# Reworked start of the kernel: four first projections accumulated together in the prologue from a repacked weight array

A Trainium2 kernel in Tile, reviewed for correctness before it was run.

## The reference

~~~python
import jax, jax.numpy as jnp
from jax import lax
import numpy as np
D_MODEL = 2048
BATCH = 1
SEQ = 512
DEPTH = 1
HEAD_DIM = 64
ATT_WIDTH = 1024
RWKV_WIDTH = 1024
MIX_WIDTH = ATT_WIDTH + RWKV_WIDTH
N_ATT_HEADS = ATT_WIDTH // HEAD_DIM
N_RWKV_HEADS = RWKV_WIDTH // HEAD_DIM
DIL_PATTERNS = ((128, 1), (512, 4), (2048, 16))
ATT_BLOCK = 128
ROPE_THETA = 10000.0
DECAY_LORA = 64
AAA_LORA = 64
GATE_LORA = 160
NORM_EPS = 1e-5
LNX_EPS = 64e-5
SHIFT_WIDTH = 3 * RWKV_WIDTH + DECAY_LORA + AAA_LORA + GATE_LORA
IN_WIDTH = 4 * ATT_WIDTH + SHIFT_WIDTH + RWKV_WIDTH
kernel_name = 'hymba_rwkv7_dilated_attention_hybrid'
def rms_norm(x, g):
    xf = x.astype(jnp.float32)
    y = xf * lax.rsqrt(jnp.mean(xf * xf, axis=-1, keepdims=True) + NORM_EPS)
    return (y * g.astype(jnp.float32)).astype(x.dtype)
def apply_rope(t, pos):
    inv_freq = ROPE_THETA ** (-jnp.arange(0, HEAD_DIM, 2, dtype=jnp.float32) / HEAD_DIM)
    ang = pos.astype(jnp.float32)[:, None] * inv_freq[None, :]
    cos = jnp.cos(ang)[None, :, None, :]
    sin = jnp.sin(ang)[None, :, None, :]
    t = t.astype(jnp.float32)
    t1, t2 = t[..., : HEAD_DIM // 2], t[..., HEAD_DIM // 2:]
    return jnp.concatenate([t1 * cos - t2 * sin, t2 * cos + t1 * sin], axis=-1)
def dilated_window_attention(q, k, v, dilation, n_back):
    B, S, H, Dh = q.shape
    L = S // dilation
    nb = -(-L // ATT_BLOCK)
    Lp = nb * ATT_BLOCK
    def to_classes(t):
        t = t.reshape(B, L, dilation, H, Dh).transpose(0, 2, 3, 1, 4)
        return jnp.pad(t, ((0, 0), (0, 0), (0, 0), (0, Lp - L), (0, 0)))
    def windows(t):
        t = jnp.pad(t, ((0, 0), (0, 0), (0, 0), (ATT_BLOCK, 0), (0, 0)))
        t = t.reshape(B, dilation, H, nb + 1, ATT_BLOCK, Dh)
        return jnp.concatenate([t[:, :, :, :-1], t[:, :, :, 1:]], axis=4)
    qb = to_classes(q).reshape(B, dilation, H, nb, ATT_BLOCK, Dh)
    kw = windows(to_classes(k))
    vw = windows(to_classes(v))
    s = jnp.einsum('bdhnqc,bdhnkc->bdhnqk', qb, kw)
    qi = jnp.arange(ATT_BLOCK)[:, None]
    ki = jnp.arange(2 * ATT_BLOCK)[None, :]
    rel = ATT_BLOCK + qi - ki
    band = (rel >= 0) & (rel <= n_back)
    blk = jnp.arange(nb)[:, None, None]
    valid = band[None] & ((blk > 0) | (ki[None] >= ATT_BLOCK))
    s = jnp.where(valid, s, -jnp.inf)
    m = jnp.max(s, axis=-1, keepdims=True)
    p = jnp.exp(s - m)
    den = jnp.sum(p, axis=-1)
    o = jnp.einsum('bdhnqk,bdhnkc->bdhnqc', p, vw) / den[..., None]
    lse = m[..., 0] + jnp.log(den)
    o = o.reshape(B, dilation, H, Lp, Dh)[:, :, :, :L].transpose(0, 3, 1, 2, 4).reshape(B, S, H, Dh)
    lse = lse.reshape(B, dilation, H, Lp)[:, :, :, :L].transpose(0, 3, 1, 2).reshape(B, S, H)
    return o, lse
def dilated_mixture_attention(q, k, v, pos):
    B, S, _ = q.shape
    q = apply_rope(q.reshape(B, S, N_ATT_HEADS, HEAD_DIM), pos) * (HEAD_DIM ** -0.5)
    k = apply_rope(k.reshape(B, S, N_ATT_HEADS, HEAD_DIM), pos)
    v = v.reshape(B, S, N_ATT_HEADS, HEAD_DIM)
    outs, lses = [], []
    for window, dilation in DIL_PATTERNS:
        o, lse = dilated_window_attention(q, k, v, dilation, window // dilation)
        outs.append(o)
        lses.append(lse)
    wts = jax.nn.softmax(jnp.stack(lses), axis=0)
    o = jnp.einsum('pbsh,pbshc->bshc', wts, jnp.stack(outs))
    return o.reshape(B, S, ATT_WIDTH)
def rwkv7_recurrence(r, w, k, v, a, b):
    B, S, H, N = r.shape
    def step(state, inp):
        r_t, w_t, k_t, v_t, a_t, b_t = inp
        sa = jnp.einsum('bhij,bhj->bhi', state, a_t)
        state = (state * w_t[:, :, None, :] + sa[..., None] * b_t[:, :, None, :]
                 + v_t[..., None] * k_t[:, :, None, :])
        y = jnp.einsum('bhij,bhj->bhi', state, r_t)
        return state, y
    xs = tuple(t.transpose(1, 0, 2, 3) for t in (r, w, k, v, a, b))
    init = jnp.zeros((B, H, N, N), jnp.float32)
    _, y = lax.scan(step, init, xs)
    return y.transpose(1, 0, 2, 3)
def rwkv7_time_mix(u, z, mu, w0, w2, a0, a2, g2, k_k, k_a, r_k, lnx_g, lnx_b):
    B, S, _ = u.shape
    R = RWKV_WIDTH
    u_prev = jnp.pad(u, ((0, 0), (1, 0), (0, 0)))[:, :S]
    u = u + (u_prev - u) * mu
    r, k, v, wl, al, gl = jnp.split(
        u, [R, 2 * R, 3 * R, 3 * R + DECAY_LORA, 3 * R + DECAY_LORA + AAA_LORA], axis=-1)
    w_log = -jax.nn.softplus(-(w0 + jnp.matmul(jnp.tanh(wl), w2))) - 0.5
    decay = jnp.exp(-jnp.exp(w_log))
    a = jax.nn.sigmoid(a0 + jnp.matmul(al, a2))
    g = jnp.matmul(jax.nn.sigmoid(gl), g2)
    def heads(t):
        return t.reshape(B, S, N_RWKV_HEADS, HEAD_DIM)
    kk = heads(k * k_k)
    kk = kk / jnp.maximum(jnp.sqrt(jnp.sum(kk * kk, axis=-1, keepdims=True)), 1e-12)
    k = k * (1.0 + (a - 1.0) * k_a)
    rh, kh, vh, ah = heads(r), heads(k), heads(v), heads(a)
    y = rwkv7_recurrence(rh, heads(decay), kh, vh, -kk, kk * ah)
    mean = jnp.mean(y, axis=-1, keepdims=True)
    var = jnp.mean(jnp.square(y - mean), axis=-1, keepdims=True)
    y = ((y - mean) * lax.rsqrt(var + LNX_EPS)).reshape(B, S, R) * lnx_g + lnx_b
    bonus = (jnp.sum(rh * kh * r_k, axis=-1, keepdims=True) * vh).reshape(B, S, R)
    return (y + bonus) * g * jax.nn.silu(z)
def setup_inputs(seed: int = 0) -> dict:
    key = jax.random.key(seed)
    ks = jax.random.split(key, 16)
    f32 = jnp.float32
    R = RWKV_WIDTH
    x = jax.random.normal(ks[0], (BATCH, SEQ, D_MODEL), f32)
    norm_g = 1.0 + 0.02 * jax.random.normal(ks[1], (DEPTH, D_MODEL), f32)
    w_in = jax.random.normal(ks[2], (DEPTH, D_MODEL, IN_WIDTH), f32) * D_MODEL ** -0.5
    shift_mu = jax.random.uniform(ks[3], (DEPTH, SHIFT_WIDTH), f32)
    w0 = jnp.linspace(-6.0, -1.0, R, dtype=f32)[None, :] + 0.1 * jax.random.normal(ks[4], (DEPTH, R), f32)
    w2 = jax.random.normal(ks[5], (DEPTH, DECAY_LORA, R), f32) * (0.1 * DECAY_LORA ** -0.5)
    a0 = 0.1 * jax.random.normal(ks[6], (DEPTH, R), f32)
    a2 = jax.random.normal(ks[7], (DEPTH, AAA_LORA, R), f32) * (0.5 * AAA_LORA ** -0.5)
    g2 = jax.random.normal(ks[8], (DEPTH, GATE_LORA, R), f32) * GATE_LORA ** -0.5
    k_k = 0.85 + 0.02 * jax.random.normal(ks[9], (DEPTH, R), f32)
    k_a = 1.0 + 0.02 * jax.random.normal(ks[10], (DEPTH, R), f32)
    r_k = -0.04 + 0.05 * jax.random.normal(ks[11], (DEPTH, N_RWKV_HEADS, HEAD_DIM), f32)
    lnx_g = 1.0 + 0.02 * jax.random.normal(ks[12], (DEPTH, R), f32)
    lnx_b = 0.02 * jax.random.normal(ks[13], (DEPTH, R), f32)
    w_out = jax.random.normal(ks[14], (DEPTH, MIX_WIDTH, D_MODEL), f32) * MIX_WIDTH ** -0.5
    final_g = 1.0 + 0.02 * jax.random.normal(ks[15], (D_MODEL,), f32)
    return {'x': x, 'norm_g': norm_g, 'w_in': w_in, 'shift_mu': shift_mu, 'w0': w0,
            'w2': w2, 'a0': a0, 'a2': a2, 'g2': g2, 'k_k': k_k, 'k_a': k_a, 'r_k': r_k,
            'lnx_g': lnx_g, 'lnx_b': lnx_b, 'w_out': w_out, 'final_g': final_g}
def reference(x, norm_g, w_in, shift_mu, w0, w2, a0, a2, g2, k_k, k_a, r_k,
              lnx_g, lnx_b, w_out, final_g):
    B, S, _ = x.shape
    pos = jnp.arange(S, dtype=jnp.int32)
    A = ATT_WIDTH
    splits = [A, 2 * A, 3 * A, 4 * A, 4 * A + SHIFT_WIDTH]
    for l in range(DEPTH):
        h = rms_norm(x, norm_g[l])
        proj = jnp.matmul(h, w_in[l]).astype(jnp.float32)
        q, k, v, z_att, u_shift, z_rwkv = jnp.split(proj, splits, axis=-1)
        att = dilated_mixture_attention(q, k, v, pos) * jax.nn.silu(z_att)
        rwk = rwkv7_time_mix(u_shift, z_rwkv, shift_mu[l], w0[l], w2[l], a0[l], a2[l],
                             g2[l], k_k[l], k_a[l], r_k[l], lnx_g[l], lnx_b[l])
        mix = jnp.concatenate([att, rwk], axis=-1).astype(x.dtype)
        x = x + jnp.matmul(mix, w_out[l])
    return rms_norm(x, final_g)
_first_inputs = setup_inputs
def setup_inputs(seed=0):
    import zlib
    import numpy as np
    out = dict(_first_inputs(seed))
    spreads = {}
    factors = {'norm_g': 5.602,
     'w2': 64.0,
     'a0': 5.931,
     'k_k': 64.0,
     'k_a': 8.0,
     'lnx_g': 64.0,
     'lnx_b': 64.0,
     'final_g': 7.548}
    for name, (base, spread) in spreads.items():
        noise = np.random.default_rng([zlib.crc32(name.encode()), seed]).standard_normal(out[name].shape)
        drawn = base * np.exp(spread * noise) if base else spread * noise
        out[name] = __import__('jax').numpy.asarray(drawn.astype(out[name].dtype))
    for name, factor in factors.items():
        out[name] = (out[name] * factor).astype(out[name].dtype)
    return out
_narrow_inputs = setup_inputs
def setup_inputs(seed=0):
    out = dict(_narrow_inputs(seed))
    wider = {'k_k': 12.0, 'lnx_g': 8.54, 'lnx_b': 7.61, 'final_g': 3.09}
    for name, times in wider.items():
        mean = out[name].mean()
        out[name] = (mean + times * (out[name] - mean)).astype(out[name].dtype)
    return out
_drawn_inputs = setup_inputs
def setup_inputs(seed=0):
    import zlib
    import numpy as np
    out = dict(_drawn_inputs(seed))
    spreads = {}
    factors = {}
    for name, (base, spread) in spreads.items():
        noise = np.random.default_rng([zlib.crc32(name.encode()), seed]).standard_normal(out[name].shape)
        drawn = base * np.exp(spread * noise) if base else spread * noise
        out[name] = __import__('jax').numpy.asarray(drawn.astype(out[name].dtype))
    for name, factor in factors.items():
        out[name] = (out[name] * factor).astype(out[name].dtype)
    return out
~~~

## The kernel before

This version passed the check below.

Parts that the change does not touch are left out, as marked.

~~~python
import math
from contextlib import ExitStack
import numpy as np
import concourse.bass as bass
import concourse.tile as tile
from concourse import mybir
from concourse.masks import make_identity
from concourse._compat import with_exitstack
F32 = mybir.dt.float32
F32R = mybir.dt.float32r
I32 = mybir.dt.int32
AF = mybir.ActivationFunctionType
ALU = mybir.AluOpType
AX = mybir.AxisListType
PSUM = bass.MemoryType.PSUM
DRAM = bass.MemoryType.DRAM
P = 128
T = 512
D = 2048
KT = D // P
NP = 8
C = 64
NCH = T // C
KAPPA = math.exp(-0.5)
EPS = 1e-5
LNX_EPS = 64e-5
VB = 352
PV = {}
# ... lines 29 to 33 left out
NPV = _o
# ... lines 35 to 49 left out
class Engine:
    def __init__(self, model, eng, fixed, rate):
        self.model, self.eng, self.fixed, self.rate, self.busy = model, eng, fixed, rate, 0.0
    def cost(self, op, o, args):
        rate = self.rate
        if op == "reciprocal":
            rate = 0.0062
        elif op == "memset":
            return 0.04 + 0.0009 * math.prod(o.shape[1:])
        elif op in ("tensor_scalar", "tensor_copy") and self.fixed == 0.07:
            rate = 0.0006
        return self.fixed + rate * math.prod((args[0] if op == "tensor_reduce" else o).shape[1:])
    def __getattr__(self, op):
        fn = getattr(self.eng, op)
        def call(o, *args, **kw):
            m = self.model
            ins = [a for a in (*args, *kw.values()) if hasattr(a, "tensor")]
            start = max(self.busy, m.clock, m.after([o], ins))
            self.busy = start + self.cost(op, o, ins)
            m.done(self.busy, [o], ins, 0.12)
            return fn(o, *args, **kw)
        return call
    def when(self):
        return self.busy
class Tensor(Engine):
# ... lines 75 to 77 left out
    def __getattr__(self, op):
        fn = getattr(self.eng, op)
        def call(o, lhs, rhs, **kw):
            m = self.model
            rows = o.shape[0]
            load = rows * 0.00084
            passes = 2 if rhs.dtype != F32R and op == "matmul" else 1
            hold = math.prod(rhs.shape[1:]) * (1 if rhs.dtype == F32R else 2) / 2400
            if rows < P and o.offset >= 64 * 512:
                hold, passes = 0.02, 1
            w = max(m.after([], [lhs, rhs]), m.read.get(o.name, 0.0))
            for _ in range(passes):
                self.start = max(m.clock, self.start + load, w)
                m.clock = self.start + hold + 0.003
            m.done(m.clock, [o], [lhs, rhs], 0.2)
            return fn(o, lhs, rhs, **kw)
        return call
class Queue(Engine):
    def __init__(self, model, eng):
        super().__init__(model, eng, 0.47, 0.0)
    def dma_start(self, o, i):
        m = self.model
        self.busy = max(self.busy, m.clock, m.after([], [i]), m.read.get(o.name, 0.0)) + 0.47
        m.done(self.busy, [o], [i], 2.0 + math.prod(o.shape) / 90e3)
        return self.eng.dma_start(o, i)
@with_exitstack
def hymba_kernel(ctx: ExitStack, tc: tile.TileContext, xT, x, wa, wb, wo, pv, w2a2, g2, fg,
                 cst, rope, amask, bmask, out):
    nc = tc.nc
    ctx.enter_context(tc.manual_schedule())
    model = Model()
    V = Engine(model, nc.vector, 0.07, 0.00104)
    S = Engine(model, nc.scalar, 0.06, 0.00095)
    G = Engine(model, nc.gpsimd, 0.15, 0.0020)
    TE = Tensor(model, nc.tensor)
    Q = Queue(model, nc.sync)
    hp = ctx.enter_context(tc.tile_pool(name="hp", bufs=1))
    cp = ctx.enter_context(tc.tile_pool(name="cp", bufs=1))
    wp = ctx.enter_context(tc.tile_pool(name="wp", bufs=3))
    kp = ctx.enter_context(tc.tile_pool(name="kp", bufs=1))
    sp = ctx.enter_context(tc.tile_pool(name="sp", bufs=4))
    pm = ctx.enter_context(tc.tile_pool(name="pm", bufs=4, space=PSUM))
    pp = ctx.enter_context(tc.tile_pool(name="pp", bufs=4, space=PSUM))
    dp = ctx.enter_context(tc.tile_pool(name="dp", bufs=1, space=DRAM))
    K2N, K4N, RAWN, AHEAD = 20, 11, 2, 2
    def k2(shape, name, dt=F32):
        return kp.tile(shape, dt, tag="k2", bufs=K2N, name=name)
    def k4(shape, name, dt=F32):
        return kp.tile(shape, dt, tag="k4", bufs=K4N, name=name)
    def ps(name, shape=(P, 512)):
        return pp.tile(list(shape), F32, tag="ps", name=name)
    def small(shape, name, bufs=12, dt=F32):
        return sp.tile(shape, dt, tag=f"s{shape[1]}", bufs=4 if shape[1] == 4 else bufs, name=name)
    pvt = cp.tile([P, NPV], F32, name="pvt")
    nc.scalar.dma_start(pvt, pv)
    def col(n, i):
        return pvt[:, PV[n] + i:PV[n] + i + 1]
    csts = cp.tile([P, 256], F32, name="csts")
    ident = csts[:, 0:128]
    maskmq = csts[:, 128:256]
    bmt = cp.tile([P, P], F32, name="bmt")
    ones = k2([P, P], "ones")
    V.memset(ones, 1.0)
    bonesr = cp.tile([P, P], F32R, name="bonesr")
    hw0 = cp.tile([P, 16], F32, name="hw0")
    omu = cp.tile([P, 27], F32, name="omu")
    V.tensor_scalar(omu, pvt[:, 0:27], -1.0, 1.0, ALU.mult, ALU.add)
    warm = cp.tile([P, 1], F32, name="warm")
    S.activation(warm, ones[:, 0:1], AF.Tanh)
    hth, htl, normed = [], [], []
    rstd = cp.tile([P, T], F32, name="rstd")
    rtok = cp.tile([P, 4], F32, name="rtok")
    kt_b, xt_b, xq_b = [], [], []
    def prologue():
        acc = k2([P, T], "acc")
        xs, sqs = [], []
        def load_x(k):
            xs.append(k2([P, T], f"xk{k}"))
            Q.dma_start(xs[k], xT[k])
        def square(k):
            if k == 0:
                sqs.append(xs[0])
                return
            sq = k2([P, T], f"xsq{k}")
            S.activation(sq, xs[k], AF.Square)
            G.tensor_tensor(acc, acc, sq, ALU.add)
        load_x(0)
        feed.load(0, 2)
        feed.load(1, 2)
        load_x(1)
        feed.load(0, 2)
        feed.load(1, 2)
        for k in range(KT):
            if k >= 2:
                load_x(k)
            if k in (6, 7):
                feed.load()
            hh = hp.tile([P, T], F32R, tag=f"hh{k}", name=f"hh{k}")
            hl = hp.tile([P, T], F32R, tag=f"hl{k}", name=f"hl{k}")
            S.activation(hh, xs[k], AF.Copy, scale=col("norm_g", k))
            V.scalar_tensor_tensor(hl, xs[k], col("norm_g", k), hh.bitcast(F32), ALU.mult, ALU.subtract)
            if k == 0:
                G.tensor_tensor(acc, xs[0], xs[0], ALU.mult)
            if k in (0, 2):
                feed.split(k // 2, 2, 0)
                feed.split(k // 2, 2, 1)
            if k >= 1:
                square(k)
            if k in (8, 9):
                feed.split(0)
                feed.split(1)
            hth.append(hh)
            htl.append(hl)
        Q.dma_start(csts, cst[:, 0:256])
        feed.load()
        feed.load()
        start(rms(acc), 0.916, acc)
        for i in range(2):
            xq_b.append(dp.tile([NCH, P, 32], F32, name=f"xq{i}"))
            xt_b.append(cp.tile([P, NCH, C], F32, name=f"xtf{i}"))
            kt_b.append([cp.tile([P, NCH, C], F32, name=f"kt{i}{h}") for h in range(2)])
        start(later(), 23.7)
    def later():
        bones = k2([P, P], "bones")
        Q.dma_start(bones, cst[:, 256:384])
        Q.dma_start(bmt, bmask)
        yield 1.59, bones
        V.tensor_copy(bonesr, bones)
        V.tensor_scalar(hw0, pvt[:, PV["w0"]:PV["w0"] + 16], 0.5, None, ALU.mult)
        for i in range(2):
            G.memset(xt_b[i], 0.0)
            for h in range(2):
                G.tensor_copy(kt_b[i][h][H[h]], ident[H[h], H[h]][:, None, :].to_broadcast([64, NCH, C]))
                yield 0.5, G
    def rms(acc):
        pr = ps("pr")
        for t in range(4):
            TE.matmul(pr[:, t:t + 1], acc[:, t * P:(t + 1) * P], ones[:, 0:1], start=True, stop=True)
        ms = small([P, 4], "ms")
        V.tensor_scalar(ms, pr[:, 0:4], 1.0 / D, EPS, ALU.mult, ALU.add)
        rs = yield from rsqrt(ms, "in")
        V.tensor_copy(rtok, rs)
        dg = k2([P, T], "dg")
        for t in range(4):
            V.tensor_scalar(dg[:, t * P:(t + 1) * P], ident, rtok[:, t:t + 1], None, ALU.mult)
        yield 1.266, dg
        prb = ps("prb")
        TE.matmul(prb, ones, dg, start=True, stop=True)
        V.tensor_copy(rstd, prb)
        normed.append(True)
    chunks = []
    extra = {3}
    class Feeder:
        def __init__(self):
            self.loaded = self.split_done = self.taken = 0
            self.raw, self.hl = {}, {}
        def load(self, i=None, nparts=1):
            part = 0
            if i is None:
                i = self.loaded
                if i >= len(chunks):
                    return
                self.loaded += 1
            elif i in self.raw:
                part = 1
            else:
                self.loaded += 1
            src, shape, name = chunks[i]
            n = shape[1] * shape[2]
            raw = self.raw.get(i) if part else wp.tile([P, 1024], F32, tag="raw", bufs=RAWN, name=f"raw{i}_{name}")
# ... lines 248 to 252 left out
        def split(self, part, nparts=2, i=None):
            i = self.split_done if i is None else i
            if i >= len(chunks) or i not in self.raw:
                return
            src, shape, name = chunks[i]
            n = shape[1] * shape[2]
            if part == 0:
                if i in extra:
                    self.hl[i] = (k4([P, 1024], f"whi{i}", F32R), k4([P, 1024], f"wlo{i}", F32R))
                else:
                    self.hl[i] = (wp.tile([P, 1024], F32R, tag="whi", name=f"whi{i}"),
                                  wp.tile([P, 1024], F32R, tag="wlo", name=f"wlo{i}"))
            hi, lo = self.hl[i]
            sl = slice(part * n // nparts, (part + 1) * n // nparts)
            raw = self.raw[i]
            S.activation(hi[:, sl], raw[:, sl], AF.Copy)
            V.tensor_tensor(lo[:, sl], raw[:, sl], hi[:, sl].bitcast(F32), ALU.subtract)
            if part == nparts - 1:
                self.split_done += 1
                del self.raw[i]
        def get(self):
            i = self.taken
            self.taken += 1
            src, shape, name = chunks[i]
            n = shape[1] * shape[2]
            hi, lo = self.hl.pop(i)
            return (hi[:, :n].rearrange("p (a b) -> p a b", b=shape[2]),
                    lo[:, :n].rearrange("p (a b) -> p a b", b=shape[2]))
        def tick(self, j):
            if self.split_done < self.taken + AHEAD or self.split_done in extra:
                if j in (1, 3):
                    self.split(j // 2)
            if j == 4 and self.loaded < self.split_done + RAWN:
                self.load()
    feed = Feeder()
    sides = []
    deferred = []
# ... lines 290 to 295 left out
    def pump():
        credit[0] = min(CAP, credit[0] + SHARE * (model.clock - mark[0]))
        mark[0] = model.clock
        if model.clock < last[0] + QUANT:
            return
        for s_ in sorted(sides, key=lambda s: (s[2], s[1])):
            while s_[1] <= model.clock and credit[0] > (-DEBT, 0, -99.0)[s_[2]]:
                t = model.clock
                try:
# ... lines 305 to 313 left out
        mark[0] = model.clock
    def first_evac(f, a):
        while not normed:
            yield 0.675
        f(a)
# ... lines 319 to 322 left out
    CAP, SHARE, DEBT = 0.8, 1.4, 2.4
    def start(gen, *wait, rank=1):
        sides.append([gen, wait_for(*(wait or (0.0,))), rank])
    def after(n, fn):
        deferred.append([n, fn])
    def step():
        for d_ in list(deferred):
            d_[0] -= 1
            if d_[0] <= 0:
                deferred.remove(d_)
                d_[1]()
        pump()
    items = []
    def add_a(nt, name, fn):
        for kc in range(2):
            chunks.append((wa[nt, :, kc * 8:kc * 8 + 8, :], (P, 8, P), name))
        items.append(("a", name, fn))
    def add_aa(nts, names, fns):
        for kc in range(2):
            for nt, name in zip(nts, names):
                chunks.append((wa[nt, :, kc * 8:kc * 8 + 8, :], (P, 8, P), name))
        items.append(("aa", names, fns))
    def add_v(b, fn):
        for kc in range(8):
            chunks.append((wb[b, :, kc * 2:kc * 2 + 2, :], (P, 2, VB), f"v{b}"))
        items.append(("v", b, fn))
    def add_o(nb, fn):
        for kc in range(8):
            chunks.append((wo[nb, :, kc * 2:kc * 2 + 2, :], (P, 2, 512), f"o{nb}"))
        items.append(("o", nb, fn))
    def add_half(nb, half, fn, last):
        for kc in range(4):
            if last:
                extra.add(len(chunks))
            chunks.append((wo[nb, :, kc * 4:kc * 4 + 4, half * 256:half * 256 + 256], (P, 4, 256), f"o{nb}{half}"))
        items.append(("t" if last else "h", nb, fn))
    def add_call(fn):
        items.append(("c", None, fn))
    def run_main():
        for kind, name, fn in items:
            if kind == "c":
                fn()
            elif kind == "a":
                acc_ps = pm.tile([P, T], F32, tag="mm", name=f"mm_{name}")
                for kc in range(2):
                    hi, lo = feed.get()
                    for kk in range(8):
                        k = kc * 8 + kk
                        TE.matmul(acc_ps, hi[:, kk, :], hth[k], start=(k == 0), stop=False)
                        step()
                        TE.matmul(acc_ps, hi[:, kk, :], htl[k], start=False, stop=False)
                        step()
                        TE.matmul(acc_ps, lo[:, kk, :], hth[k], start=False, stop=(k == KT - 1))
                        feed.tick(kk)
                        step()
                after(2, lambda f=fn, a=acc_ps: f(a))
            elif kind == "aa":
                accs = [pm.tile([P, T], F32, tag="mm", name=f"mm_{nm}") for nm in name]
                for kc in range(2):
                    hl = [feed.get() for _ in name]
                    for kk in range(8):
                        k = kc * 8 + kk
                        for i, (hi, lo) in enumerate(hl):
                            TE.matmul(accs[i], hi[:, kk, :], hth[k], start=(k == 0), stop=False)
                            step()
                            TE.matmul(accs[i], hi[:, kk, :], htl[k], start=False, stop=False)
                            step()
                            TE.matmul(accs[i], lo[:, kk, :], hth[k], start=False, stop=(k == KT - 1))
                            feed.tick((2 * kk + i) % 8)
                            step()
                for f, a in zip(fn, accs):
                    start(first_evac(f, a))
            elif kind == "h":
                accs = [pm.tile([P, 256], F32, tag="mm", name=f"mh{t}") for t in range(4)]
                for kc in range(4):
                    hi, lo = feed.get()
                    for kk in range(4):
                        k = kc * 4 + kk
                        for t in range(4):
                            tsl = slice(t * P, (t + 1) * P)
                            TE.matmul(accs[t], mh[k][:, tsl], hi[:, kk, :], start=(k == 0), stop=False)
                            TE.matmul(accs[t], mh[k][:, tsl], lo[:, kk, :], start=False, stop=False)
                            step()
                            TE.matmul(accs[t], ml[k][:, tsl], hi[:, kk, :], start=False, stop=(k == KT - 1))
                            feed.tick((kk * 4 + t) % 8)
                            step()
                after(2, lambda f=fn, a=accs: f(a))
            elif kind == "t":
                hl = [feed.get() for _ in range(4)]
                for t in range(4):
                    tsl = slice(t * P, (t + 1) * P)
                    a = pp.tile([P, 256], F32, tag="ps", name=f"mt{t}")
                    for k in range(KT):
                        hi, lo = (w[:, k % 4, :] for w in hl[k // 4])
                        TE.matmul(a, mh[k][:, tsl], hi, start=(k == 0), stop=False)
                        TE.matmul(a, mh[k][:, tsl], lo, start=False, stop=False)
                        TE.matmul(a, ml[k][:, tsl], hi, start=False, stop=(k == KT - 1))
                        step()
                    fn(t, a)
            else:
                n = VB if kind == "v" else 512
                while deferred and kind == "v":
                    deferred.pop(0)[1]()
                pool, tag = (pp, "ps") if kind == "o" and name % 2 else (pm, "mm")
                acc_ps = [pool.tile([P, 512], F32, tag=tag, name=f"m{kind}{name}{t}") for t in range(4)]
                hs_, ls_ = (hth, htl) if kind == "v" else (mh, ml)
                for kc in range(8):
                    hi, lo = feed.get()
                    for kk in range(2):
                        k = kc * 2 + kk
                        for t in range(4):
                            o = acc_ps[t][:, 0:n]
                            tsl = slice(t * P, (t + 1) * P)
                            TE.matmul(o, hs_[k][:, tsl], hi[:, kk, :], start=(k == 0), stop=False)
                            step()
                            TE.matmul(o, hs_[k][:, tsl], lo[:, kk, :], start=False, stop=False)
                            step()
                            TE.matmul(o, ls_[k][:, tsl], hi[:, kk, :], start=False, stop=(k == KT - 1))
                            feed.tick(kk * 4 + t)
                            step()
                after(2, lambda f=fn, a=acc_ps: f(a))
    def until(cond):
        while not cond():
            idle(0.2)
    def drain():
        while sides or deferred:
            step()
            idle(1.0)
    def shift_evac(src, mu, name, rows=P, scaled=True):
        u = k2([P, T + 1], f"u_{name}")
        G.memset(u[:rows, 0:1], 0.0)
# ... lines 454 to 467 left out
    def spill_out(key, t):
        d = dp.tile([P, T], F32, name=f"sp_{key}")
        Q.dma_start(d, t)
        spill[key] = d
    H = [slice(0, 64), slice(64, 128)]
    def evac(o, i, scale=None):
        if V.busy + 0.1 < S.busy:
            if scale is None:
                V.tensor_copy(o, i)
            else:
                V.tensor_scalar(o, i, scale, None, ALU.mult)
        elif scale is None:
            S.copy(o, i)
        else:
            S.activation(o, i, AF.Copy, scale=scale)
    state = {}
    scanned, solved, merged, half = set(), set(), set(), {}
    def c3(t):
        return t.rearrange("p (c t) -> p c t", t=C)
    def hilo(src, name):
        hi = k2([P, T], f"h_{name}", F32R)
        lo = k2([P, T], f"l_{name}", F32R)
        S.activation(hi, src, AF.Copy)
        V.tensor_tensor(lo, src, hi.bitcast(F32), ALU.subtract)
        return hi, lo
    def blocks(dst, src, flip, name):
        z = k2([P, NCH, C], name)
        V.transpose(z.rearrange("p c t -> p (c t)"), src)
        yield 0.1, z
        for h in range(2):
            for i in range(2):
                for j in range(2):
                    if not flip and i == j:
                        continue
                    r = 64 * h + 32 * i
                    ro = 64 * (1 - h if flip else h) + 32 * j
                    evac(dst(h)[ro:ro + 32, :, 32 * i:32 * i + 32], z[r:r + 32, :, 32 * j:32 * j + 32])
                    yield 0.3
    wsp = {}
    def wprep(p):
        pc = slice(p * P, (p + 1) * P)
        wst = k2([P, 2, P], f"wst{p}")
        for h in range(2):
            Q.dma_start(wst[H[h]], w2a2[:, pc].rearrange("(j p) n -> p j n", j=2))
        yield 0.304, wst
        wsh = cp.tile([P, 2, P], F32R, tag="wsh", bufs=1, name=f"wsh{p}")
        wsl = cp.tile([P, 2, P], F32R, tag="wsl", bufs=1, name=f"wsl{p}")
        S.activation(wsh, wst, AF.Copy)
        yield 0.1, wsh
        V.tensor_tensor(wsl, wst, wsh.bitcast(F32), ALU.subtract)
        wsp[p] = (wsh, wsl)
    def pre(p, r, k, v):
        kt, xt = kt_b[p % 2], xt_b[p % 2]
        wsh, wsl = wsp.pop(p)
        kk = k2([P, T], f"kk{p}")
        S.activation(kk, k, AF.Copy, scale=col("k_k", p))
        sq = k2([P, T], f"sq{p}")
        S.activation(sq, kk, AF.Square)
        yield 0.0, sq
        zq = k2([P, T], f"zq{p}")
        V.transpose(zq, sq)
        rq, rt = (k2([P, 32], f"{n}{p}") for n in ("rq", "rt"))
        G.memset(rq[:, 16:32], 0.0)
        V.tensor_reduce(rq[:, 0:16].rearrange("p (b c) -> p c b", b=2), zq.rearrange("p (c b s) -> p c b s", b=2, s=32), AX.X, ALU.add)
        V.transpose(rt, rq)
        ssd = dp.tile([2, NCH, 2, 2, 32], F32, name=f"ssd{p}")
        for h in range(2):
            for i in range(2):
                for b in range(2):
                    r0 = 64 * h + 32 * i + 8 * b
                    Q.dma_start(ssd[i, :, h, b], rt[r0:r0 + 8])
        ssb = k2([P, 2, 32], f"ssb{p}")
        for g in range(4):
            Q.dma_start(ssb[32 * g:32 * g + 32], ssd.rearrange("i c h b t -> (c h b) i t"))
        yield 0.0
        pw = ps(f"pw{p}")
        TE.matmul(pw, wsh[:, 0, :], tws[0], start=True, stop=False)
        TE.matmul(pw, wsl[:, 0, :], tws[0], start=False, stop=True)
        sw = k2([P, T], f"sw{p}")
        S.activation(sw, pw, AF.Tanh, bias=hw0[:, p:p + 1], scale=0.5)
        V.tensor_scalar(sw, sw, 0.5, 0.5, ALU.mult, ALU.add)
        yield 1.895
        pa = ps(f"pa{p}")
        TE.matmul(pa, wsh[:, 1, :], tws[1], start=True, stop=False)
        TE.matmul(pa, wsl[:, 1, :], tws[1], start=False, stop=True)
        a = k2([P, T], f"a{p}")
        S.activation(a, pa, AF.Tanh, bias=hw0[:, 8 + p:9 + p], scale=0.5)
        cum = k2([P, T], f"cum{p}")
        for j in range(4):
# ... lines 557 to 559 left out
        W = k2([P, NCH, C + 1], f"W{p}")
        G.memset(W[:, :, 0:1], 1.0)
        S.activation(W[:, :, 1:C + 1], c3(cum), AF.Exp, scale=-KAPPA)
        wi = k2([P, NCH, C], f"wi{p}")
        S.activation(wi, c3(cum), AF.Exp, scale=KAPPA)
        yield 0.1, wi
        bt = k2([P, T], f"bt{p}")
        V.tensor_tensor(bt, kk, a, ALU.mult)
        while p >= 3 and p - 3 not in scanned:
            yield 0.5
        wc = small([P, NCH], f"wc{p}")
        V.tensor_copy(wc[:, :, None], W[:, :, C:C + 1])
        F = [k4([P, NCH, P], f"F{h}_{p}") for h in range(2)]
# ... lines 573 to 604 left out
        md = dp.tile([NCH, P, 32], F32, name=f"md{p}")
# ... lines 606 to 612 left out
        rn2 = sp.tile([P, 32], F32, tag="rn2", bufs=2, name=f"rn2_{p}")
# ... lines 614 to 634 left out
        A = [k2([P, NCH, C], f"A{h}_{p}") for h in range(2)]
# ... lines 636 to 654 left out
    def subst(p, Mp, rn2):
# ... lines 656 to 658 left out
        XT = sp.tile([P, 8, 32], F32, tag="XT", bufs=1, name=f"XT{p}")
        tmp = sp.tile([P, 8, 32], F32, tag="Xtmp", bufs=1, name=f"Xtmp{p}")
# ... lines 661 to 677 left out
    def merges(p):
# ... lines 679 to 685 left out
        yield 0.531, xd
        def merge(lhs, xs, tag, blocks):
            xn = k2([P, NCH, 32], f"xn{tag}{p}")
            V.transpose(xn.rearrange("p c t -> p (c t)"), xs.rearrange("p c t -> p (c t)"))
# ... lines 690 to 708 left out
    def scan(p):
# ... lines 710 to 713 left out
        Y = ps(f"Y{p}", (P, NCH, C))
        for c in range(NCH):
# ... lines 716 to 718 left out
            R = small([P, C], f"R{p}_{c}", bufs=4)
# ... lines 720 to 723 left out
            U = small([P, C], f"U{p}_{c}", bufs=4)
# ... lines 725 to 876 left out
    def att(g):
        units = [(2 * g + pr_, t) for pr_ in range(2) for t in range(4)]
        po, ssb_, pts = {}, {}, {}
        for u in range(len(units) + 2):
# ... lines 881 to 908 left out
            if u >= 2:
                pair, t = units[u - 2]
                tsl = slice(t * P, (t + 1) * P)
                if t == 0:
                    po[pair] = pm.tile([P, T], F32, tag="mm", name=f"po{pair}")
# ... lines 914 to 937 left out
    def gl128_evac(p_):
        d = shift_evac(p_, PV["mu_gl"], "gl128")
        sig(d, d)
        glt[0] = cp.tile([P, T], F32R, tag="ph", bufs=2, name="g128h")
        glt[1] = cp.tile([P, T], F32R, tag="ph", bufs=2, name="g128l")
# ... lines 943 to 951 left out
    def gate_g(p):
# ... lines 953 to 957 left out
        gh = cp.tile([P, 2, P], F32R, tag="wsh", bufs=1, name=f"gh{p}")
        gl = cp.tile([P, 2, P], F32R, tag="wsl", bufs=1, name=f"gl{p}")
# ... lines 960 to 988 left out
    KO = list(range(8, 16)) + list(range(8))
    mh, ml = [], []
    def mix_split():
        for i, f in enumerate(KO):
            while mix[f] is None:
                yield 4.614
            h_ = hp.tile([P, T], F32R, tag=f"hh{i}", name=f"mh{f}")
            l_ = hp.tile([P, T], F32R, tag=f"hl{i}", name=f"ml{f}")
# ... lines 997 to 1002 left out
    ssq = cp.tile([P, 4, 5], F32, name="ssq")
# ... lines 1004 to 1008 left out
    def out_add(t, nb, sl, i, a):
# ... lines 1010 to 1012 left out
        if i < 4:
            G.tensor_tensor(y, y, fgt[nb][:, sl], ALU.mult)
    def out_evac(nb, accs):
        for t in range(4):
            out_add(t, nb, slice(0, 512), nb, accs[t])
    def half_evac(accs):
        for t in range(4):
            out_add(t, 3, slice(0, 256), 3, accs[t])
    def last_evac(t, a):
        out_add(t, 3, slice(256, 512), 4, a)
# ... lines 1023 to 1028 left out
        for nb in (0, 2, 1):
            y = yt[t, nb]
            if nb == 2:
                S.activation(y, y, AF.Copy, scale=rs_)
            else:
                V.tensor_scalar(y, y, rs_, None, ALU.mult)
            Q.dma_start(row[:, nb * 512:(nb + 1) * 512], y)
        y = yt[t, 3]
        S.activation(y[:, 0:256], y[:, 0:256], AF.Copy, scale=rs_)
        V.scalar_tensor_tensor(y[:, 256:512], y[:, 256:512], rs_, fgt[3][:, 256:512], ALU.mult, ALU.mult)
        Q.dma_start(row[:, 1536:2048], y)
    rkv = {}
    tlh = {}
    tws = []
    def lora_evac(p_):
        t_ = shift_evac(p_, PV["mu"] + 24, "lora")
        S.activation(t_[0:64], t_[0:64], AF.Tanh)
        start(lora_stack(t_), 0.0, t_)
    def stack(dst, src, los):
        S.activation(dst, src, AF.Copy)
        for r in los:
            V.tensor_tensor(dst[r], src[r], dst[r].bitcast(F32), ALU.subtract)
    def lora_stack(t_):
        dup = [k2([P, T], f"dup{j}") for j in range(2)]
        for j in range(2):
            for h in range(2):
                Q.dma_start(dup[j][H[h]], t_[H[j]])
        yield 0.06, dup[0], dup[1]
        for j in range(2):
            tw = cp.tile([P, T], F32R, tag="ph", bufs=2, name=f"tws{j}")
            stack(tw, dup[j], (H[1],))
            tws.append(tw)
    def rkv_evac(p, which, mi, p_):
        rkv[p, which] = shift_evac(p_, PV["mu"] + mi, f"{which}{p}")
        if which == "v":
            r, k, v = (rkv.pop((p, n)) for n in "rkv")
            start(pre(p, r, k, v), 0.0, v)
    add_aa((0, 9), ("lora", "k0"), (lora_evac, lambda a: rkv_evac(0, "k", 8, a)))
    NZ, EARLY = 6, {3:1,5:1}
    zs = iter(range(NZ))
    def add_z(n):
        for _ in range(n):
            p = next(zs, None)
            if p is not None:
                add_a(42 + p, f"z{p}", lambda a, p=p: gate(p, a))
    for p in range(NP):
        add_z(EARLY.get(p, 0))
        add_call(lambda p=p: until(lambda: p < 4 or p - 4 in scanned))
        if p:
            add_a(1 + 8 + p, f"k{p}", lambda a, p=p: rkv_evac(p, "k", 8 + p, a))
        add_a(1 + p, f"r{p}", lambda a, p=p: rkv_evac(p, "r", p, a))
        add_call(lambda p=p: start(wprep(p)))
        add_a(1 + 16 + p, f"v{p}", lambda a, p=p: rkv_evac(p, "v", 16 + p, a))
    add_z(NZ)
    add_call(lambda: until(lambda: NP - 1 in half))
    add_call(v_alloc)
    for b in range(3):
        add_v(b, lambda a, b=b: v_evac(b, a))
        if b == 0:
            add_call(lambda: until(lambda: 6 in scanned))
    add_call(att_consts)
    for g in range(4):
        for i in range(4):
            add_a(25 + 4 * g + i, f"qk{g}{i}", lambda a, g=g, i=i: rope_evac(g, i, a))
    add_a(41, "gl128", gl128_evac)
    for p in range(NP):
        add_call(lambda p=p: start(gate_g(p), 0.21))
        add_a(50 + p, f"z{8 + p}", lambda a, p=p: gate(8 + p, a))
    for p in range(NZ, NP):
        add_call(lambda p=p: fetch_y(p, f"o{p}"))
        if p == NP - 1:
            add_call(lambda: pre_mix())
        add_a(42 + p, f"z{p}", lambda a, p=p: gate(p, a))
    def pre_mix():
        drain()
# ... lines 1104 to 1107 left out
    def pre_out():
        drain()
        for nb in range(4):
            f_ = k2([P, 512], f"fg{nb}")
            Q.dma_start(f_, fg[nb * 512:(nb + 1) * 512][None, :].to_broadcast([P, 512]))
            fgt.append(f_)
        residual(0)
    add_call(pre_out)
    for nb in range(3):
        add_o(nb, lambda a, nb=nb: out_evac(nb, a))
        add_call(lambda nb=nb: residual(nb + 1))
    add_half(3, 0, half_evac, False)
    add_half(3, 1, last_evac, True)
    prologue()
    run_main()
    drain()
def _consts():
    i = np.arange(P)
    cst = np.zeros((P, 386), np.float32)
    cst[:, 0:128] = np.eye(P)
    s = (i % 64)[:, None]
    t = np.arange(64)[None, :]
    cst[:, 128:192] = t > s
    cst[:, 192:256] = t >= s
    cst[:, 256:384] = (i[:, None] // 64) == (i[None, :] // 64)
    cst[:, 384:386] = (i[:, None] // 64) == np.arange(2)[None, :]
    inv = (np.float32(10000.0) ** (-np.arange(0, 64, 2, dtype=np.float32) / np.float32(64))).astype(np.float32)
    ang = np.arange(T, dtype=np.float32)[:, None] * inv[None, :]
    rope = np.stack([np.tile(np.cos(ang).T, (4, 1)), np.tile(np.sin(ang).T, (4, 1))]).astype(np.float32)
    am = np.zeros((P, 1280), np.float32)
    o = 0
    for tt in range(4):
# ... lines 1140 to 1144 left out
        o += 128 * (tt + 1)
    bm = np.ones((P, P), np.float32)
    bm[:, ::C] = 0.0
    return cst, rope, am, bm
def _layout(inp):
    f = {k: np.asarray(v) for k, v in inp.items()}
    A = 1024
    w = f["w_in"][0]
# ... lines 1153 to 1161 left out
    for g in range(4):
        for j in range(2):
            for half in range(2):
                cols.append((j * A + (4 * g + h4) * 64 + half * 32 + i32).reshape(-1))
    cols.append(np.arange(lo0 + 128, lo0 + 256))
    for p in range(8):
        cols.append(3 * A + p * P + np.arange(P))
    zr = base + 3 * A + 288
    for p in range(8):
        cols.append(zr + p * P + np.arange(P))
    nt = len(cols)
    cols = np.concatenate(cols)
    wa = w[:, cols].reshape(KT, P, nt, P).transpose(2, 1, 0, 3)
    vcols = np.concatenate([2 * A + np.arange(A), lo0 + 256 + np.arange(32)])
    wb = w[:, vcols].reshape(KT, P, 3, VB).transpose(2, 1, 0, 3)
    wo = f["w_out"][0].reshape(KT, P, 4, 512)
    wo = wo[list(range(8, 16)) + list(range(8))].transpose(2, 1, 0, 3)
    mu = f["shift_mu"][0]
    pv = np.zeros((P, NPV), np.float32)
    def put(n, i, v):
        pv[:len(v), PV[n] + i] = v
    for i in range(24):
        put("mu", i, mu[i * P:(i + 1) * P])
    put("mu", 24, mu[3072:3200])
    put("mu_gl", 0, mu[3200:3328])
    put("mu_gl", 1, mu[3328:3360])
    for n in ("w0", "a0", "k_k", "k_a", "lnx_g", "lnx_b"):
        for i in range(8):
            put(n, i, f[n][0][i * P:(i + 1) * P])
    rk = f["r_k"][0].reshape(-1)
    for i in range(8):
        put("r_k", i, rk[i * P:(i + 1) * P])
    for i in range(16):
        put("norm_g", i, f["norm_g"][0][i * P:(i + 1) * P])
    x = f["x"][0]
    cst, rope, am, bm = _consts()
    arrs = dict(xT=x.T.reshape(KT, P, T), x=x, wa=wa, wb=wb, wo=wo, pv=pv,
                w2a2=np.concatenate([f["w2"][0], f["a2"][0]], 0), g2=f["g2"][0], fg=f["final_g"],
                cst=cst, rope=rope, amask=am, bmask=bm)
    return {k: np.ascontiguousarray(v) for k, v in arrs.items()}
def kernel(**inputs):
    import concourse.bacc as _bacc
    from concourse.bass_utils import run_bass_kernel_spmd as _run
    arrs = _layout(inputs)
    nc = _bacc.Bacc("TRN2", target_bir_lowering=False, num_devices=1)
    arrays, args = {}, []
    for name, a in arrs.items():
        arrays[f"in_{name}_dram"] = a
        args.append(nc.dram_tensor(f"in_{name}_dram", a.shape, mybir.dt.from_np(a.dtype), kind="ExternalInput").ap())
    args.append(nc.dram_tensor("out_0_dram", (T, D), F32, kind="ExternalOutput").ap())
    with tile.TileContext(nc) as tc:
        hymba_kernel(tc, *args)
    r = _run(nc, [arrays], core_ids=[0])
    return np.asarray(r.results[0]["out_0_dram"]).reshape(1, T, D)
~~~

## The change

The change starts the tensor engine as soon as the first slices of x and the weights arrive. A new host array `wf` holds the weights of the LoRA, k0, r0 and v0 tiles, ordered by contraction step, so the prologue can build all four accumulators while x streams in. A few dummy matmuls on `ones` warm the array beforehand. The RMS statistic is computed during the last contraction steps, and the four evacuations are then started as side work ahead of the ordinary tile loop.

~~~diff
--- before.py
+++ after.py
@@ -100,9 +100,9 @@
         self.busy = max(self.busy, m.clock, m.after([], [i]), m.read.get(o.name, 0.0)) + 0.47
         m.done(self.busy, [o], [i], 2.0 + math.prod(o.shape) / 90e3)
         return self.eng.dma_start(o, i)
 @with_exitstack
-def hymba_kernel(ctx: ExitStack, tc: tile.TileContext, xT, x, wa, wb, wo, pv, w2a2, g2, fg,
+def hymba_kernel(ctx: ExitStack, tc: tile.TileContext, xT, x, wf, wa, wb, wo, pv, w2a2, g2, fg,
                  cst, rope, amask, bmask, out):
     nc = tc.nc
     ctx.enter_context(tc.manual_schedule())
     model = Model()
@@ -149,55 +149,83 @@
     rtok = cp.tile([P, 4], F32, name="rtok")
     kt_b, xt_b, xq_b = [], [], []
     def prologue():
         acc = k2([P, T], "acc")
-        xs, sqs = [], []
-        def load_x(k):
-            xs.append(k2([P, T], f"xk{k}"))
-            Q.dma_start(xs[k], xT[k])
+        xs = []
+        def load_x(kc):
+            for k in (2 * kc, 2 * kc + 1):
+                xs.append(k2([P, T], f"xk{k}"))
+                Q.dma_start(xs[k], xT[k])
+        def halves(k):
+            hh = hp.tile([P, T], F32R, tag=f"hh{k}", name=f"hh{k}")
+            hl = hp.tile([P, T], F32R, tag=f"hl{k}", name=f"hl{k}")
+            S.activation(hh, xs[k], AF.Copy, scale=col("norm_g", k))
+            V.scalar_tensor_tensor(hl, xs[k], col("norm_g", k), hh.bitcast(F32), ALU.mult, ALU.subtract)
+            hth.append(hh)
+            htl.append(hl)
         def square(k):
             if k == 0:
-                sqs.append(xs[0])
+                G.tensor_tensor(acc, xs[0], xs[0], ALU.mult)
                 return
             sq = k2([P, T], f"xsq{k}")
             S.activation(sq, xs[k], AF.Square)
             G.tensor_tensor(acc, acc, sq, ALU.add)
-        load_x(0)
+        warm_ps = ps("warm")
+        for _ in range(8):
+            nc.tensor.matmul(warm_ps[:, 0:P], ones, ones, start=True, stop=True)
+        xs.append(k2([P, T], "xk0"))
+        Q.dma_start(xs[0], xT[0])
         feed.load(0, 2)
-        feed.load(1, 2)
+        xs.append(k2([P, T], "xk1"))
+        Q.dma_start(xs[1], xT[1])
+        feed.load(0, 2)
         load_x(1)
-        feed.load(0, 2)
-        feed.load(1, 2)
-        for k in range(KT):
-            if k >= 2:
-                load_x(k)
-            if k in (6, 7):
-                feed.load()
-            hh = hp.tile([P, T], F32R, tag=f"hh{k}", name=f"hh{k}")
-            hl = hp.tile([P, T], F32R, tag=f"hl{k}", name=f"hl{k}")
-            S.activation(hh, xs[k], AF.Copy, scale=col("norm_g", k))
-            V.scalar_tensor_tensor(hl, xs[k], col("norm_g", k), hh.bitcast(F32), ALU.mult, ALU.subtract)
-            if k == 0:
-                G.tensor_tensor(acc, xs[0], xs[0], ALU.mult)
-            if k in (0, 2):
-                feed.split(k // 2, 2, 0)
-                feed.split(k // 2, 2, 1)
-            if k >= 1:
-                square(k)
-            if k in (8, 9):
-                feed.split(0)
-                feed.split(1)
-            hth.append(hh)
-            htl.append(hl)
-        Q.dma_start(csts, cst[:, 0:256])
         feed.load()
-        feed.load()
-        start(rms(acc), 0.916, acc)
+        load_x(2)
+        halves(0)
+        feed.split(0, 2, 0)
+        halves(1)
+        feed.split(1, 2, 0)
+        square(0)
+        square(1)
+        for k in (2, 3):
+            halves(k)
+            square(k)
+        accs = [pm.tile([P, T], F32, tag="mm", name=f"mm_{nm}") for nm in ("lora", "k0", "r0", "v0")]
+        for kc in range(8):
+            if kc + 3 < 8:
+                load_x(kc + 3)
+            feed.load()
+            feed.split(0)
+            feed.split(1)
+            if kc + 2 < 8:
+                for k in (2 * kc + 4, 2 * kc + 5):
+                    halves(k)
+                    square(k)
+            if kc == 3:
+                Q.dma_start(csts, cst[:, 0:256])
+            if kc == 5:
+                start(rms(acc), 0.916, acc)
+            hi, lo = feed.get()
+            for kk in range(2):
+                k = 2 * kc + kk
+                for i in range(4):
+                    w = 4 * kk + i
+                    TE.matmul(accs[i], hi[:, w, :], hth[k], start=(k == 0), stop=False)
+                    step()
+                    TE.matmul(accs[i], hi[:, w, :], htl[k], start=False, stop=False)
+                    step()
+                    TE.matmul(accs[i], lo[:, w, :], hth[k], start=False, stop=(k == KT - 1))
+                    step()
+        start(wprep(0))
+        for i, f in enumerate((lora_evac, lambda a: rkv_evac(0, "k", 8, a), lambda a: rkv_evac(0, "r", 0, a),
+                               lambda a: rkv_evac(0, "v", 16, a))):
+            start(first_evac(f, accs[i]))
         for i in range(2):
             xq_b.append(dp.tile([NCH, P, 32], F32, name=f"xq{i}"))
             xt_b.append(cp.tile([P, NCH, C], F32, name=f"xtf{i}"))
             kt_b.append([cp.tile([P, NCH, C], F32, name=f"kt{i}{h}") for h in range(2)])
-        start(later(), 23.7)
+        start(later(), 1.0)
     def later():
         bones = k2([P, P], "bones")
         Q.dma_start(bones, cst[:, 256:384])
         Q.dma_start(bmt, bmask)
@@ -225,9 +253,9 @@
         TE.matmul(prb, ones, dg, start=True, stop=True)
         V.tensor_copy(rstd, prb)
         normed.append(True)
     chunks = []
-    extra = {3}
+    extra = set()
     class Feeder:
         def __init__(self):
             self.loaded = self.split_done = self.taken = 0
             self.raw, self.hl = {}, {}
@@ -336,13 +364,8 @@
     def add_a(nt, name, fn):
         for kc in range(2):
             chunks.append((wa[nt, :, kc * 8:kc * 8 + 8, :], (P, 8, P), name))
         items.append(("a", name, fn))
-    def add_aa(nts, names, fns):
-        for kc in range(2):
-            for nt, name in zip(nts, names):
-                chunks.append((wa[nt, :, kc * 8:kc * 8 + 8, :], (P, 8, P), name))
-        items.append(("aa", names, fns))
     def add_v(b, fn):
         for kc in range(8):
             chunks.append((wb[b, :, kc * 2:kc * 2 + 2, :], (P, 2, VB), f"v{b}"))
         items.append(("v", b, fn))
@@ -375,24 +398,8 @@
                         TE.matmul(acc_ps, lo[:, kk, :], hth[k], start=False, stop=(k == KT - 1))
                         feed.tick(kk)
                         step()
                 after(2, lambda f=fn, a=acc_ps: f(a))
-            elif kind == "aa":
-                accs = [pm.tile([P, T], F32, tag="mm", name=f"mm_{nm}") for nm in name]
-                for kc in range(2):
-                    hl = [feed.get() for _ in name]
-                    for kk in range(8):
-                        k = kc * 8 + kk
-                        for i, (hi, lo) in enumerate(hl):
-                            TE.matmul(accs[i], hi[:, kk, :], hth[k], start=(k == 0), stop=False)
-                            step()
-                            TE.matmul(accs[i], hi[:, kk, :], htl[k], start=False, stop=False)
-                            step()
-                            TE.matmul(accs[i], lo[:, kk, :], hth[k], start=False, stop=(k == KT - 1))
-                            feed.tick((2 * kk + i) % 8)
-                            step()
-                for f, a in zip(fn, accs):
-                    start(first_evac(f, a))
             elif kind == "h":
                 accs = [pm.tile([P, 256], F32, tag="mm", name=f"mh{t}") for t in range(4)]
                 for kc in range(4):
                     hi, lo = feed.get()
@@ -517,8 +524,10 @@
         V.tensor_tensor(wsl, wst, wsh.bitcast(F32), ALU.subtract)
         wsp[p] = (wsh, wsl)
     def pre(p, r, k, v):
         kt, xt = kt_b[p % 2], xt_b[p % 2]
+        while p not in wsp or len(tws) < 2:
+            yield 0.3
         wsh, wsl = wsp.pop(p)
         kk = k2([P, T], f"kk{p}")
         S.activation(kk, k, AF.Copy, scale=col("k_k", p))
         sq = k2([P, T], f"sq{p}")
@@ -1062,21 +1071,23 @@
         rkv[p, which] = shift_evac(p_, PV["mu"] + mi, f"{which}{p}")
         if which == "v":
             r, k, v = (rkv.pop((p, n)) for n in "rkv")
             start(pre(p, r, k, v), 0.0, v)
-    add_aa((0, 9), ("lora", "k0"), (lora_evac, lambda a: rkv_evac(0, "k", 8, a)))
+    for kc in range(8):
+        chunks.append((wf[kc], (P, 8, P), "f"))
     NZ, EARLY = 6, {3:1,5:1}
     zs = iter(range(NZ))
     def add_z(n):
         for _ in range(n):
             p = next(zs, None)
             if p is not None:
                 add_a(42 + p, f"z{p}", lambda a, p=p: gate(p, a))
     for p in range(NP):
+        if p == 0:
+            continue
         add_z(EARLY.get(p, 0))
         add_call(lambda p=p: until(lambda: p < 4 or p - 4 in scanned))
-        if p:
-            add_a(1 + 8 + p, f"k{p}", lambda a, p=p: rkv_evac(p, "k", 8 + p, a))
+        add_a(1 + 8 + p, f"k{p}", lambda a, p=p: rkv_evac(p, "k", 8 + p, a))
         add_a(1 + p, f"r{p}", lambda a, p=p: rkv_evac(p, "r", p, a))
         add_call(lambda p=p: start(wprep(p)))
         add_a(1 + 16 + p, f"v{p}", lambda a, p=p: rkv_evac(p, "v", 16 + p, a))
     add_z(NZ)
@@ -1171,8 +1182,10 @@
         cols.append(zr + p * P + np.arange(P))
     nt = len(cols)
     cols = np.concatenate(cols)
     wa = w[:, cols].reshape(KT, P, nt, P).transpose(2, 1, 0, 3)
+    first = [0, 9, 1, 17]
+    wf = wa[first].reshape(4, P, 8, 2, P).transpose(2, 1, 3, 0, 4).reshape(8, P, 8, P)
     vcols = np.concatenate([2 * A + np.arange(A), lo0 + 256 + np.arange(32)])
     wb = w[:, vcols].reshape(KT, P, 3, VB).transpose(2, 1, 0, 3)
     wo = f["w_out"][0].reshape(KT, P, 4, 512)
     wo = wo[list(range(8, 16)) + list(range(8))].transpose(2, 1, 0, 3)
@@ -1194,9 +1207,9 @@
     for i in range(16):
         put("norm_g", i, f["norm_g"][0][i * P:(i + 1) * P])
     x = f["x"][0]
     cst, rope, am, bm = _consts()
-    arrs = dict(xT=x.T.reshape(KT, P, T), x=x, wa=wa, wb=wb, wo=wo, pv=pv,
+    arrs = dict(xT=x.T.reshape(KT, P, T), x=x, wf=wf, wa=wa, wb=wb, wo=wo, pv=pv,
                 w2a2=np.concatenate([f["w2"][0], f["a2"][0]], 0), g2=f["g2"][0], fg=f["final_g"],
                 cst=cst, rope=rope, amask=am, bmask=bm)
     return {k: np.ascontiguousarray(v) for k, v in arrs.items()}
 def kernel(**inputs):
~~~

## The check

The check is the build for the chip, then a run in the instruction-level simulator with its race detector on. The run must end, and the outputs must be finite and agree with the reference within bounds. The ways it can end:

A. it passes
B. a data race: two accesses to the same memory (SBUF, PSUM or DRAM) that nothing orders, a PSUM bank conflict among them
C. a semaphore race: a wait that different increments can meet, or an increment or clear that is not ordered with a wait and can change what the wait sees
D. deadlock or hang: instructions wait on each other for ever, whether the build finds the cycle, the simulator stops, or the run times out
E. NaN or inf turns up in an output or on the way
F. wrong values: finite, but they differ from the reference by more than the check allows
G. a read of memory that was never written or still holds another tile's data, or an access out of bounds
H. the build refuses the kernel: no space, an operand or instruction that the hardware rules do not allow, or a check of the builder such as low-precision accumulation
I. the chip stops the program with an error

## The review, before the run

**Layout of `wf`.** `wa` is [nt, p, kt, n]. `wa[first].reshape(4, P, 8, 2, P).transpose(2, 1, 3, 0, 4)` gives [kc, p, kk, i, n], so slot `w = 4 * kk + i` is right for `k = 2 * kc + kk`. `first = [0, 9, 1, 17]` is lora, k0, r0, v0, in the order of `accs`. The argument order in `arrs` matches the new signature.

**Feeder counts.** Before the loop, chunk 0 is loaded and split and chunk 1 is loaded. Trip kc loads chunk kc+2, splits kc+1 and takes kc.
- `raw` (2 slots): chunk kc+2 reuses the slot of chunk kc, which is already split.
- `whi`/`wlo` (3 slots): chunk kc+1 reuses kc-2, whose matmuls are already emitted.
- At the end taken=8, split=9, loaded=10. Chunk 8 is therefore ready for k1, and each later `a`, `v` or `o` chunk splits one and loads one.
- The `h` item ticks 16 times per chunk, so splits run 1→3→5→7→8. All four chunks of `t` are ready, and `extra = set()` loses nothing.

**x, halves, acc.** `xs` is appended strictly in index order. `halves` reaches k=2kc+5, up to 15, before trip kc's matmuls. All squares are emitted by kc=5, just before `start(rms(acc), 0.916, acc)`. `csts` is loaded at kc=3, before `dg` reads `ident`. Live `k2` tiles in the prologue are `ones`, `acc`, at most six x tiles and the temporaries, far below 20.

**Warm matmuls.** They read `ones` after its memset and write one `ps` bank that nobody reads. They run in order on one engine, and the slot is released afterwards. Bypassing `TE` only leaves them out of the timing model.

**Accumulation groups.** Each of the four accumulators owns a whole bank, with `start` only at k=0. Interleaving them does not clear another group's bits, and the summation order per output is unchanged.

**The mm banks (least trusted).** All four `mm` slots hold unread sums when k1 starts. Its first matmul is emitted before any `first_evac` has run, so the tensor engine must wait for an evacuation emitted later.
- This is a cycle only if that evacuation needs tensor work queued behind the matmul. The evacuation needs `rstd`, hence the `prb` matmul of `rms`.
- By the model, from the start of kc=5, `acc` is done about 4.8 µs later and `rms` starts near 5.7. With a short `rsqrt` it ends near 12–13.
- The prologue matmuls continue for 72 × 0.216 = 15.6 µs, so `prb` precedes k1 with about 3 µs to spare.
- The sides queued at that point (`wprep`, four evacuations, `later`) issue no matmul, so nothing ahead of the evacuation depends on k1.
- The old code relied on the same handover: `h` after `o2` writes `mm` before the deferred `out_evac` is emitted.

**`later()` against `pre(0)`.** `pre` now waits for `wsp` and `tws`, but not for `hw0`, `bonesr` or `bmt`; only modelled time orders the emission.
- `later` starts at +1.0, issues `bmt` at once, and emits `bonesr` and `hw0` at about 1.6+2.2+1.6 = 5.4 µs.
- `lora_stack` needs the evacuation, a tanh, four DMA issues and the 2.4 µs landing, so `tws` is complete no earlier than about 7.1.
- `pre(0)` also waits for v0, fourth in the evacuation queue. `hw0` is therefore written first, and the kt/xt fills precede their readers.

**Evacuation order.** The four sides share one start time and a stable sort keeps lora, k0, r0, v0, so `rkv.pop` finds r and k.

**`wsh` with one buffer.** `pre(0)` reads it near +9 to +12 µs. `wprep(1)` starts after k1 and r1, about +21 µs.

**Numerics and inputs.** These are unchanged. The remaining risk is that shifted modelled times expose a slot shortage in the hidden side generators.

Chances: A 74, B 2, C 1, D 12, E 1, F 2, G 5, H 2, I 1.
Forecast: A

## The result

The version passed the check. It also gave the right result on a Trainium2 chip.

## Which parts matter

Each of these was run through the same check:

- the change without its part at lines 164 to 199 (from `load_x(0)`) of the kernel before: was refused by the build ("IndexError: index 16 for dimension 0 is out of range [0, 16) for [16, 128, 512]. Note bass does not support negative indexing. /   line 1206, in kernel: hymba_kernel(tc, *args) /   line 1112, in hymba_kernel: prologue()")

## Why

The result shows that the version holds. The one run with a part left out does not touch the ordering questions. There the old loop calls the new `load_x`, which takes two tiles per call. Counting it out, `load_x(7)` takes tiles 14 and 15 and `load_x(8)` asks for `xT[16]`. That is the IndexError printed, so the new loader and the new loop must go together. The rest rests on the code and on the pass.

**The four mm banks.** The prologue fills all four `mm` slots, one tile per entry of `accs`. In code order the first matmul of k1 comes next on the tensor engine. It needs a slot that the lora evacuation still has to read.
- That evacuation is emitted later, from a side generator. It passes `while not normed:` only after `TE.matmul(prb, ones, dg, start=True, stop=True)` has been emitted.
- The wait resolves if `prb` stands before k1's first matmul, because the evacuation then, as far as the printed lines show, needs nothing queued behind that matmul.
- `if kc == 5: start(rms(acc), 0.916, acc)` leaves three trips of 24 matmuls, 72 in all. At about 0.216 µs each that is 15.6 µs of model time, against the review's 12 to 13 µs from the same point to the end of `rms`, the wait for `acc` included.
- A start at `kc == 7` would leave 24 matmuls, about 5.2 µs. By the review's figures `acc` would be done by then and `rms` itself takes about 6 to 7 µs, so it would still be running. Then `prb` would sit behind k1's matmul while that matmul waited for an evacuation that follows `prb`: a cycle. Not run.

**Weight order.** The axes after the reshape are tile i, partition, kc, kk, column. `transpose(2, 1, 3, 0, 4)` makes the slot `4 * kk + i`, which is what `w = 4 * kk + i` reads. Swapping the kk and i axes would give finite but wrong projections. Not run. `first = [0, 9, 1, 17]` matches the old tile numbers of lora, k0, r0 and v0.

**Accumulation.** Each accumulator has its own bank and `start=(k == 0)` appears once per bank. The Trainium skill's "PSUM — Partial Sum Buffer" page says a first matmul clears the written bits of the whole bank over the quadrants it writes. Two of these groups in one bank would have damaged each other. The warm matmuls write a separate `ps` tile that nothing reads.

**Weight buffers.** Trip kc loads chunk kc+2, splits kc+1 and takes kc. With two raw slots, chunk kc+2 follows chunk kc, which is already split. With three `whi`/`wlo` slots, chunk kc+1 follows kc-2, whose matmuls are already emitted. The loop ends with 8 taken, 9 split and 10 loaded, so k1's first `feed.get()` finds chunk 8.

**pre(0).** `while p not in wsp or len(tws) < 2:` replaces an order that the old loop gave by position. Without it, `wsp.pop(0)` or `tws[0]` could fail while the kernel is being built. Not run. `rkv.pop` works because the evacuations are started as lora, k0, r0, v0 and the sort is stable.

**Constants.** `hw0` and `bonesr` have no such guard. They are written in `later()`, brought forward from 23.7 to 1.0, and come before their readers only through modelled times. Memory that was never written is NaN in the simulator, so the pass shows that the reads came after the writes in this build.

The evidence does not settle the size of either time margin. Parts of the pump and several side generators are left out, and no run that got that far moved the start of `rms` or of `later()`.

## On a chip

A right result on a Trainium2 chip is already reported, so what stays open is speed. The Trainium skill's "TensorE: Matmul & The Clock Gate" page puts the release of the array's clock at about 3.4 µs of sustained work in a free-running window. Nothing shown tells whether the eight warm matmuls gain time.

## The review in hindsight

The forecast was right. The step that decided it was the paragraph on the mm banks, which put the waiter (k1's first matmul) before the evacuation in code order. It then asked the right question, whether that evacuation "needs tensor work queued behind the matmul". It counted 72 remaining matmuls against the modelled end of `rms`, and it found in the old `h` after `o2` the same handover, already known to work.

One real weakness remains. The end of `rms` at 12 to 13 µs assumes "a short `rsqrt`" and a pump that does not hold the generator back, so about 3 µs of margin is an estimate. The pass confirms the order, but not that margin. The review also said correctly that `pre` has no guard for `hw0` or `bonesr` and that "only modelled time orders the emission".

The layout and feeder counts were worked through with numbers and stand.

## What to carry to other kernels

When a prologue takes every slot of a PSUM pool and `tc.manual_schedule()` fixes the tensor engine's order, list in code order the next tensor-engine write to that pool and everything needed by the pending evacuation that frees its slot; any matmul that this evacuation needs must be emitted before that write. Where generators released by a modelled clock set this order, count the remaining matmuls against the modelled time until the generator emits that matmul, its waits included. When work moves from a loop to a prologue, check that every order the loop gave by position is replaced by a guard or by a start order. A helper changed in what one call takes must change together with all its callers, as the refused build shows.
